# A change to a kernel

A Trainium2 kernel in Tile. Each change is traced through the code before it is run; then its result is given, and at the end why.

## The inputs

From the reference program:

~~~python
D_MODEL = 1024
BATCH = 1
SEQ = 512
DEPTH = 2
DEC_BATCH = 8
DEC_SEQ = 16
PAST_LEN = 512
CHUNK = 64
Q_BLOCK = 128
EPS = 1e-6
A_CHUNK = 128
A_GROUPS = 4
A_GROUP_DIM = 128
A_HALF = A_GROUPS * A_GROUP_DIM
B_HEADS = 8
B_KV_HEADS = 2
B_HEAD_DIM = 64
B_TOPK_MAX = 256
IDX_HEADS = 8
IDX_DIM = 32
C_HEADS = 8
C_HEAD_DIM = 64
N_BRANCH = 3
D_FF = ((8 * D_MODEL // 3 + 255) // 256) * 256
PLE_DIM = 256
IN_COLS = (2 * A_HALF + (B_HEADS + 2 * B_KV_HEADS) * B_HEAD_DIM + IDX_HEADS * IDX_DIM + IDX_DIM
           + IDX_HEADS + 3 * C_HEADS * C_HEAD_DIM + N_BRANCH * D_MODEL)
kernel_name = 'hybrid_gmlp_dsa_stickbreak_stream_step'
_drawn_inputs = setup_inputs
def setup_inputs(seed: int = 0) -> dict:
    key = jax.random.key(seed)
    ks = jax.random.split(key, 32)
    def nrm(k, shape, scale=1.0):
        return jax.random.normal(k, shape, jnp.float32) * scale
    def gain(k, shape):
        return 1.0 + nrm(k, shape, 0.01)
    return {
        'x_prompt': nrm(ks[0], (BATCH, SEQ, D_MODEL)),
        'x_sample': nrm(ks[1], (DEC_BATCH, DEC_SEQ, D_MODEL)),
        'cache_b_k': nrm(ks[2], (DEPTH, DEC_BATCH, PAST_LEN, B_KV_HEADS, B_HEAD_DIM)),
        'cache_b_v': nrm(ks[3], (DEPTH, DEC_BATCH, PAST_LEN, B_KV_HEADS, B_HEAD_DIM)),
        'cache_b_kidx': nrm(ks[4], (DEPTH, DEC_BATCH, PAST_LEN, IDX_DIM)),
        'cache_c_k': nrm(ks[5], (DEPTH, DEC_BATCH, PAST_LEN, C_HEADS, C_HEAD_DIM)),
        'cache_c_v': nrm(ks[6], (DEPTH, DEC_BATCH, PAST_LEN, C_HEADS, C_HEAD_DIM)),
        'p_prompt': nrm(ks[7], (DEPTH, BATCH, SEQ, PLE_DIM)),
        'p_sample': nrm(ks[8], (DEPTH, DEC_BATCH, DEC_SEQ, PLE_DIM)),
        'norm_mix': gain(ks[9], (DEPTH, D_MODEL)),
        'w_in': nrm(ks[10], (DEPTH, D_MODEL, IN_COLS), D_MODEL ** -0.5),
        'gate_bias': nrm(ks[11], (DEPTH, N_BRANCH * D_MODEL), 0.01),
        'a_vnorm': gain(ks[12], (DEPTH, A_HALF)),
        'a_ws': nrm(ks[13], (DEPTH, A_GROUPS, A_CHUNK, A_CHUNK), A_CHUNK ** -0.5),
        'a_bias': 1.0 + nrm(ks[14], (DEPTH, A_GROUPS, A_CHUNK), 0.1),
        'b_qnorm': gain(ks[15], (DEPTH, B_HEAD_DIM)),
        'b_knorm': gain(ks[16], (DEPTH, B_HEAD_DIM)),
        'w_br_a': nrm(ks[17], (DEPTH, A_HALF, D_MODEL), A_HALF ** -0.5),
        'w_br_b': nrm(ks[18], (DEPTH, B_HEADS * B_HEAD_DIM, D_MODEL), (B_HEADS * B_HEAD_DIM) ** -0.5),
        'w_br_c': nrm(ks[19], (DEPTH, C_HEADS * C_HEAD_DIM, D_MODEL), (C_HEADS * C_HEAD_DIM) ** -0.5),
        'w_out': nrm(ks[20], (DEPTH, D_MODEL, D_MODEL), D_MODEL ** -0.5),
        'norm_ffn': gain(ks[21], (DEPTH, D_MODEL)),
        'w_ffn_in': nrm(ks[22], (DEPTH, D_MODEL, 2 * D_FF), D_MODEL ** -0.5),
        'w_ffn_out': nrm(ks[23], (DEPTH, D_FF, D_MODEL), D_FF ** -0.5),
        'norm_ple': gain(ks[24], (DEPTH, D_MODEL)),
        'w_ple_gate': nrm(ks[25], (DEPTH, D_MODEL, D_MODEL), D_MODEL ** -0.5),
        'w_ple_proj': nrm(ks[26], (DEPTH, PLE_DIM, D_MODEL), PLE_DIM ** -0.5),
    }
def setup_inputs(seed=0):
    import zlib
    import numpy as np
    out = dict(_drawn_inputs(seed))
    spreads = {}
    factors = {'norm_mix': 4.291,
     'gate_bias': 8.0,
     'a_vnorm': 5.789,
     'b_qnorm': 8.0,
     'b_knorm': 5.454,
     'norm_ffn': 5.736,
     'norm_ple': 8.0}
    for name, (base, spread) in spreads.items():
        noise = np.random.default_rng([zlib.crc32(name.encode()), seed]).standard_normal(out[name].shape)
        drawn = base * np.exp(spread * noise) if base else spread * noise
        out[name] = __import__('jax').numpy.asarray(drawn.astype(out[name].dtype))
    for name, factor in factors.items():
        out[name] = (out[name] * factor).astype(out[name].dtype)
    return out
~~~

## The kernel

This version passes the check below. Parts that the changes do not touch are left out, as marked.

~~~python
from contextlib import ExitStack
import numpy as np
import concourse.bass as bass
import concourse.bacc as bacc
import concourse.tile as tile
from concourse import mybir
F32 = mybir.dt.float32
F32R = mybir.dt.float32r
BF = mybir.dt.bfloat16
U32 = mybir.dt.uint32
AF = mybir.ActivationFunctionType
OP = mybir.AluOpType
AX = mybir.AxisListType
PSUM = bass.MemoryType.PSUM
L = 2
D = 1024
NP, NS = 512, 128
NT = NP + NS
HN = NT // 2
KD = D // 128
# ... lines 21 to 23 left out
PAST = 512
NW = 312
N_IQ, N_IK, N_IW, N_CV, N_BV, N_ALL = 0, 256, 288, 296, 808, 936
NK = PAST + 16
NB = 8
# ... lines 29 to 35 left out
for _n, _w in (("au", 512), ("av", 512), ("bq", 512), ("bk", 128), ("bv", 128), ("iq", 256), ("ik", 32), ("iw", 8),
               ("cq", 512), ("ck", 512), ("cv", 512), ("ga", 1024), ("gb", 1024), ("gc", 1024)):
    COL[_n] = _o
    _o += _w
def _cols(name, first, n):
    return np.arange(COL[name] + first, COL[name] + first + n)
def _bq_cols(j):
    return np.concatenate([_cols("bq", 64 * j, 64), _cols("bq", 64 * (j + 4), 64)])
def _br_b_rows():
    return np.concatenate([np.r_[64 * j:64 * j + 64, 64 * (j + 4):64 * (j + 4) + 64] for j in range(4)])
def _chunk(w, ks, cols):
    return [(w, k, cols) for k in ks]
def layer_units():
    units = []
    def full(name, arg, w, cols):
        units.append((name, arg, [_chunk(w, range(KD), cols)]))
    def av(j):
        c = _cols("av", 256 * j, 256)
        units.append(("av", j, [_chunk("w_in", range(0, 4), c), _chunk("w_in", range(4, 8), c)]))
    def branch(b, c):
        ch = [_chunk("w_in", range(KD), _cols("g" + b, 128 * c, 128))]
        if c % 2 == 0:
            ch.append([("w_br_" + b, k, np.arange(128 * e, 128 * e + 128)) for e in (c, c + 1) for k in range(4)])
        units.append(("merge_" + b, c, ch))
    nb = np.concatenate([_cols("iq", 0, 256), _cols("ik", 0, 32), _cols("iw", 0, 8), _cols("cv", 0, 512), _cols("bv", 0, 128)])
# ... lines 61 to 73 stand in the diff
        branch("a", 2 * j)
        branch("a", 2 * j + 1)
    for b in "cb":
        for c in range(KD):
            branch(b, c)
    for c in range(KD):
        full("out", c, "w_out", np.arange(128 * c, 128 * c + 128))
    m0 = 0
    for gi, n in enumerate(FGROUPS):
        for m in range(n):
            lo = 128 * (m0 + m)
            units.append(("ffn", (gi, m), [_chunk("w_ffn_in", range(KD), np.arange(lo, lo + 128)),
                                          _chunk("w_ffn_in", range(KD), np.arange(DFF + lo, DFF + lo + 128))]))
        for c in range(KD):
            units.append(("ffo", (gi, c), [_chunk("w_ffn_out", range(m0, m0 + n), np.arange(128 * c, 128 * c + 128))]))
        m0 += n
    for c in range(KD):
        ch = [_chunk("w_ple_gate", range(KD), np.arange(128 * c, 128 * c + 128))]
        if c % 4 == 0:
            ch.append([("w_ple_proj", k, np.arange(128 * e, 128 * e + 128)) for e in range(c, c + 4) for k in range(2)])
        units.append(("ple", c, ch))
# ... lines 95 to 99 left out
C_ID, C_CM, C_ADM, C_CMS, C_T, C_BO, C_IND, C_PAR, C_N = 0, 128, 256, 384, 400, 416, 418, 426, 442
G_MIX, G_FFN, G_PLE, G_BIAS, G_Q, G_K, G_N = 0, 8, 16, 24, 48, 49, 50
def constants():
# ... lines 103 to 109 left out
    c[:, C_T:C_T + 16] = (p % 16)[:, None] == t[None, :]
    c[:64, C_BO] = 1.0
    c[64:, C_BO + 1] = 1.0
    c[:, C_IND:C_IND + 8] = (p // 16)[:, None] == np.arange(8)[None, :]
# ... lines 114 to 116 left out
    e = np.zeros((128, NB, 128), np.float32)
    for b in range(NB):
        e[:, b, :] = (p[:, None] // 16 == b) & same
    return c, e.reshape(128, NB * 128)
ND, NQ, NTP, NKV = 4, 1, 2, 5
RATE_I, RATE_B, RATE_C = 6, 8, 4
def body(tc, A):
    nc = tc.nc
    with ExitStack() as ex:
        cst = ex.enter_context(tc.tile_pool(name="cst", bufs=1))
        big = ex.enter_context(tc.tile_pool(name="big", bufs=1))
        wp = ex.enter_context(tc.tile_pool(name="wp", bufs=3))
        wk = ex.enter_context(tc.tile_pool(name="wk", bufs=2))
        sm = ex.enter_context(tc.tile_pool(name="sm", bufs=4))
        ps = ex.enter_context(tc.tile_pool(name="ps", bufs=1, space=PSUM))
        K = Net(tc, A, cst, big, wp, wk, sm, ps)
        for l in range(L):
            K.layer(l)
class Net:
    def __init__(self, tc, A, cst, big, wp, wk, sm, ps):
        nc = tc.nc
        self.tc, self.nc, self.A = tc, nc, A
        self.cst, self.big, self.wp, self.wk, self.sm, self.ps = cst, big, wp, wk, sm, ps
        self.con = con = cst.tile([128, C_N], F32, name="con")
        nc.gpsimd.dma_start(con, A["con"])
        self.ident = con[:, C_ID:C_ID + 128]
        self.cmask = con[:, C_CM:C_CM + 128]
        self.adm = con[:, C_ADM:C_ADM + 128]
        self.gcol = []
        for l in range(L):
            g = cst.tile([128, G_N], F32, name=f"gcol{l}")
            nc.gpsimd.dma_start(g, A["cols"][l])
            self.gcol.append(g)
        self.ones = cst.tile([128, 1], F32, name="ones")
        nc.vector.memset(self.ones, 1.0)
        self.zero = cst.tile([128, 1], F32, name="zero")
# ... lines 153 to 161 stand in the diff
        for k in range(KD):
            if k in (0, 3, 6):
                self.load_chunk()
            nc.sync.dma_start(self.x[:, k], A["xT"][:, k])
    def load_chunk(self):
        nc, i = self.nc, self.n_loaded
        self.n_loaded += 1
        w = CHW[i % NCH]
        raw = self.wp.tile([128, 1024], F32, tag="raw", name=f"raw{i}", bufs=2)
        nc.sync.dma_start(raw[:, :w], self.A["w"][i // NCH, i % NCH, :, :w])
        hi = self.wp.tile([128, 1024], F32R, tag="hi", name=f"hi{i}")
        lo = self.wp.tile([128, 1024], F32R, tag="lo", name=f"lo{i}")
        nc.scalar.activation(hi[:, :w], raw[:, :w], AF.Copy)
        nc.vector.tensor_tensor(lo[:, :w], raw[:, :w], hi[:, :w].bitcast(F32), op=OP.subtract)
        self.ready.append((hi, lo))
# ... lines 177 to 180 left out
    def rows(self, ch, first, n, rh, rl, both=False):
        nc = self.nc
        pt = [self.ps.tile([128, 512], F32, tag="d", name="pd", bufs=ND) for _ in range(2)]
        hi, lo = ch
        def one(h, k):
            sl = slice(HN * h, HN * h + HN)
            ws = slice(128 * (first + k), 128 * (first + k) + 128)
            for i, (a, b) in enumerate(((hi, rh), (hi, rl), (lo, rh))):
                nc.tensor.matmul(pt[h][:, :HN], a[:, ws], b[:, k, sl], start=(k == 0 and i == 0), stop=(k == n - 1 and i == 2))
        for u in range(2 * n):
            one(u % 2, u // 2) if both else one(u // n, u % n)
        return pt
    def token_tiles(self, ch, width, spec, xh, xl):
        nc = self.nc
        for t in range(5):
            pt = self.ps.tile([128, 512], F32, tag="d", name="pn", bufs=ND)
            i = 0
            for (hi, lo), ks in zip(ch, spec):
                for kk, k in enumerate(ks):
                    ws = slice(width * kk, width * kk + width)
                    xt = slice(128 * t, 128 * t + 128)
                    for a, b in ((xh, hi), (xl, hi), (xh, lo)):
                        nc.tensor.matmul(pt[:, :width], a[:, k, xt], b[:, ws], start=(i == 0), stop=(i == 3 * KD - 1))
                        i += 1
            yield t, pt
    def split(self, hi, lo, src):
        self.nc.scalar.activation(hi, src, AF.Copy)
        self.nc.vector.tensor_tensor(lo, src, hi.bitcast(F32), op=OP.subtract)
# ... lines 209 to 211 left out
        return self.ps.tile([128, 512], F32, tag="tp", name=name, bufs=NTP)
    def qk2(self, name):
        return self.ps.tile([128, 2, 512], F32, tag="qk", name=name, bufs=NQ)
    def norm(self, x, g0):
        nc, gl = self.nc, self.gl
        xh = self.big.tile([128, KD, NT], F32R, tag="xh", name="xh")
        xl = self.big.tile([128, KD, NT], F32R, tag="xl", name="xl")
        acc = self.wk.tile([128, NT], F32, tag="t", name="nacc")
        for k in range(KD):
            sq = acc if k == 0 else self.wk.tile([128, NT], F32, tag="t2", name="nsq", bufs=1)
            g = gl[:, g0 + k:g0 + k + 1]
            nc.scalar.activation(xh[:, k], x[:, k], AF.Copy, scale=g)
            nc.vector.scalar_tensor_tensor(xl[:, k], x[:, k], g, xh[:, k].bitcast(F32), op0=OP.mult, op1=OP.subtract)
            nc.scalar.activation(sq, x[:, k], AF.Square)
            if k:
                nc.vector.tensor_tensor(acc, acc, sq, op=OP.add)
# ... lines 228 to 231 left out
        nc.vector.tensor_scalar(rsc, cs[:, :5], 1.0 / D, EPS, op0=OP.mult, op1=OP.add)
        nc.gpsimd.tensor_tensor(rsc, rsc, self.half[:, :5], op=OP.pow)
        rs = self.wk.tile([128, NT], F32, tag="rs", name="rs", bufs=1)
        b0, b1 = self.spread(lambda t: rsc[:, t:t + 1].to_broadcast([128, 128]))
        nc.scalar.activation(rs[:, :512], b0, AF.Copy)
        nc.scalar.activation(rs[:, 512:], b1[:, :128], AF.Copy)
# ... lines 238 to 245 left out
    def scaled(self, pt, dst, n0=0):
        for h in range(2):
            sl = slice(HN * h, HN * h + HN)
            self.nc.vector.tensor_tensor(dst[:, sl], pt[h][:, :HN], self.rs[:, sl], op=OP.mult)
    def prompt_part(self, pt, dst, mul=1.0):
        rs = self.rs
        for p, sl in ((pt[0][:, :HN], slice(0, HN)), (pt[1][:, :NP - HN], slice(HN, NP))):
            self.nc.vector.scalar_tensor_tensor(dst[:, sl], p, mul, rs[:, sl], op0=OP.mult, op1=OP.mult)
    def layer(self, l):
        self.l, self.gl = l, self.gcol[l]
        self.S = S = {}
        self.si, self.sc, self.fresh, self.done = [], [], [], set()
        self.mh = self.norm(self.x, G_MIX)
        if l:
            for k in range(KD):
# ... lines 261 to 268 stand in the diff
                phase = ExitStack()
                self.at = phase.enter_context(self.tc.tile_pool(name=f"ff{l}", bufs=2))
            ch = [self.next_chunk() for _ in chunks]
            fresh, self.fresh = self.fresh, []
            getattr(self, "u_" + name)(arg, ch)
            for q, g in fresh:
                q.append(g)
            self.advance(self.si, RATE_I if "is" not in self.done else RATE_B)
# ... lines 277 to 288 stand in the diff
                cost -= next(q[0][1])
            except StopIteration:
                self.done.add(q.pop(0)[0])
    def until(self, q, name):
        while name not in self.done:
            if not q:
                q += [g for p, g in self.fresh if p is q]
                self.fresh = [f for f in self.fresh if f[0] is not q]
            self.advance(q, 1)
    def u_nb(self, j, ch):
        nc, S, A, l = self.nc, self.S, self.A, self.l
        if j == 0:
            ib = self.at.tile([128, 5 * NW + 1152], F32, tag="oh", name="ib", bufs=1)
            S["nat"] = ib[:, 0:5 * NW].rearrange("p (t n) -> p t n", t=5)
            S["iqbd"] = ib[:, 5 * NW:5 * NW + 1024].rearrange("p (j b n) -> p j b n", j=2, b=NB)
# ... lines 304 to 306 left out
            S["kst"] = ir[:, 0:512]
# ... lines 308 to 311 left out
        for t, pt in self.token_tiles(ch, NW, (range(0, 3), range(3, 6), range(6, 8)), *self.mh):
            if j == 0:
                o = S["nat"][:, t]
            elif t < 4:
                o = self.wk.tile([128, NW], F32, tag="t2", name="nbt", bufs=1)
            else:
                o = v4[:, c0 - N_CV:c0 - N_CV + NW]
            nc.scalar.activation(o, pt[:, :NW], AF.Copy, scale=self.rsc[:, t:t + 1])
            nc.gpsimd.dma_start(A["o_nb"][l, t, :, c0:c0 + NW], o)
        if j == 0:
            nc.gpsimd.tensor_copy(v4[:, 0:NW - N_CV], S["nat"][:, 4, N_CV:NW])
            self.fresh.append((self.si, ("ip", self.index_prompt())))
            self.fresh.append((self.si, ("is", self.index_sample())))
    def vpair(self, first):
        vt = self.at.tile([128, 4, 128], F32, tag="vp", name="vp")
        self.nc.gpsimd.dma_start(vt, self.A["o_nb"][self.l, 0:4, :, first:first + 128].rearrange("t p n -> p t n"))
        return vt
    def u_av(self, j, ch):
        nc, S, l = self.nc, self.S, self.l
        if j == 0:
            va = self.big.tile([128, 5120], F32, tag="m20", name="va")
            S["v"] = va[:, :2560].rearrange("p (t n) -> p t n", t=5)
            S["au"] = va[:, 2560:].rearrange("p (g n) -> p g n", g=4)
            S["vss"] = self.sm.tile([128, 2, 5], F32, tag="vss", name="vss", bufs=1)
        v, vss = S["v"], S["vss"]
        for t, pt in self.token_tiles(ch, 256, (range(0, 4), range(4, 8)), *self.mh):
            cs = slice(256 * j, 256 * j + 256)
            nc.scalar.activation(v[:, t, cs], pt[:, :256], AF.Gelu_apprx_tanh, scale=self.rsc[:, t:t + 1])
            sq = self.wk.tile([128, 256], F32, tag="t2", name="vsq", bufs=1)
            nc.scalar.activation(sq, v[:, t, cs], AF.Square, accum_out=vss[:, j, t:t + 1])
# ... lines 342 to 350 stand in the diff
            nc.vector.tensor_tensor(rv, vss[:, 0], vss[:, 1], op=OP.add)
            nc.vector.tensor_scalar(rv, rv, 1.0 / 512, EPS, op0=OP.mult, op1=OP.add)
            nc.gpsimd.tensor_tensor(rv, rv, self.half[:, :5], op=OP.pow)
            for t in range(5):
                nc.vector.scalar_tensor_tensor(v[:, t], v[:, t], rv[:, t:t + 1], vg, op0=OP.mult, op1=OP.mult)
            nc.gpsimd.dma_start(self.A["o_av"][l], v[:, 4])
    def u_au(self, g, ch):
        nc, S = self.nc, self.S
        pt = self.rows(ch[0], 0, KD, *self.mh)
        au = S["au"][:, g]
        self.scaled(pt, au)
        nc.scalar.activation(au, au, AF.Gelu_apprx_tanh)
        v, ws, bias = S["v"], S["ws"], S["bias"]
        p0, p1 = self.tp("gm0"), self.tp("gm1")
        gs = slice(128 * g, 128 * g + 128)
# ... lines 366 to 368 left out
        t = self.wk.tile([128, NT], F32, tag="t", name="gmt")
        nc.vector.tensor_tensor(t[:, :NP].rearrange("p (c i) -> p c i", c=4), p0.rearrange("p (c i) -> p c i", c=4),
                                bias[:, g][:, None, :].to_broadcast([128, 4, 128]), op=OP.add)
        nc.vector.tensor_tensor(t[:, NP:].rearrange("p (b i) -> p b i", b=NB),
                                p1[:, :128].rearrange("p (b i) -> p b i", b=NB),
                                bias[:, g, 0:16][:, None, :].to_broadcast([128, NB, 16]), op=OP.add)
        nc.vector.tensor_tensor(au, t, au, op=OP.mult)
    def bdt(self, tag):
        t = self.at.tile([128, 1024], F32, tag=tag, name=tag, bufs=1)
        self.nc.gpsimd.memset(t, 0.0)
        return t
    def u_cq(self, j, ch):
        nc, S, rs = self.nc, self.S, self.rs
        if j == 0:
            S["cqbd"] = self.bdt("cqbd").rearrange("p (j b n) -> p j b n", j=4, b=NB)
            S["cks"] = self.at.tile([128, 4, 128], F32, tag="cks", name="cks", bufs=1)
# ... lines 385 to 407 stand in the diff
        nc = self.nc
        cs = self.tp("hcs")
        for t in range(5):
            nc.tensor.matmul(cs[:, 2 * t:2 * t + 2], sq[:, 128 * t:128 * t + 128], self.con[:, C_BO:C_BO + 2],
                             start=True, stop=True)
        r = self.sm.tile([128, 10], F32, tag="hr", name="hr")
        nc.vector.tensor_scalar(r, cs[:, :10], 1.0 / div, EPS * 64 / div, op0=OP.mult, op1=OP.add)
        nc.gpsimd.tensor_tensor(dst, r.rearrange("p (t s) -> p t s", s=2),
                                self.half[:, :10].rearrange("p (t s) -> p t s", s=2), op=OP.pow)
    def u_bk(self, j, ch):
        nc, S, l, gl = self.nc, self.S, self.l, self.gl
        pt = self.rows(ch[0], 0, KD, *self.mh)
        z = self.at.tile([128, NT], F32, tag="l", name="bkz", bufs=3)
        self.scaled(pt, z)
        sq = self.wk.tile([128, NT], F32, tag="t2", name="hsq", bufs=1)
        nc.scalar.activation(sq, z, AF.Square)
        r = self.sm.tile([128, 5, 2], F32, tag="rk", name="rk", bufs=1)
        self.head_rms(sq, r, 64)
        self.fresh.append((self.si, ("bk", self.key_norm(z, r))))
    def key_norm(self, z, r):
        nc, S, l, gl = self.nc, self.S, self.l, self.gl
        rb = self.at.tile([128, 5, 2, 64], F32, tag="l", name="hrb", bufs=3)
# ... lines 430 to 443 stand in the diff
        if j == 0:
            S["bqbd"] = self.bdt("bqbd").rearrange("p (b n) -> p b n", b=NB)
            S["bvp"] = self.vpair(N_BV)
            S["rq"] = self.sm.tile([128, 5, 4, 2], F32, tag="rq", name="rq", bufs=1)
# ... lines 448 to 454 stand in the diff
        for s in range(2):
            sl = slice(64 * s, 64 * s + 64)
            o = 64 * s + 16 * j
            nc.vector.tensor_scalar(S["bqbd"][sl, :, o:o + 16], zs[sl].rearrange("p (b t) -> p b t", b=NB),
                                    gl[sl, G_Q:G_Q + 1], None, op0=OP.mult)
        sq = self.wk.tile([128, NT], F32, tag="t2", name="hsq", bufs=1)
# ... lines 461 to 467 stand in the diff
        nc = self.nc
        o = [self.at.tile([128, 4, NT], F32R, tag=t, name=t + br, bufs=1) for t in ("oh", "ol")]
        for j in range(4):
            if br == "a":
                src = self.S["au"][:, j]
            else:
                src = self.wk.tile([128, NT], F32, tag="t", name="ot")
                nc.gpsimd.dma_start(src, self.A["s_o" + br][self.l, :, j])
            self.split(o[0][:, j], o[1][:, j], src)
        self.S["o"] = o
    def merge(self, br, c, ch):
        nc, S = self.nc, self.S
        pt = self.rows(ch[0], 0, KD, *self.mh)
        g = self.wk.tile([128, NT], F32, tag="t", name="gt")
        self.scaled(pt, g)
        gi = G_BIAS + 8 * "abc".index(br) + c
        nc.scalar.activation(g, g, AF.Sigmoid, bias=self.gl[:, gi:gi + 1])
        if c == 0:
            if br == "a":
                self.until(self.si, "is")
            if br == "c":
                self.until(self.sc, "cs")
            if br == "b":
                self.until(self.si, "bs")
            self.branch_in(br)
            if br == "a":
                S["mg"] = self.big.tile([128, KD, NT], F32, tag="m20", name="mg")
# ... lines 495 to 498 left out
        for h in range(2):
            sl = slice(HN * h, HN * h + HN)
            if br == "a":
                nc.vector.tensor_tensor(mg[:, c, sl], pb[h][:, :HN], g[:, sl], op=OP.mult)
            else:
                nc.vector.tensor_tensor(g[:, sl], pb[h][:, :HN], g[:, sl], op=OP.mult)
                nc.vector.tensor_tensor(mg[:, c, sl], mg[:, c, sl], g[:, sl], op=OP.add)
# ... lines 506 to 511 left out
    def u_out(self, c, ch):
        S = self.S
        if c == 0:
            mh = self.big.tile([128, KD, NT], F32R, tag="xh", name="mh")
            ml = self.big.tile([128, KD, NT], F32R, tag="xl", name="ml")
# ... lines 517 to 519 left out
            S["x"] = self.big.tile([128, KD, NT], F32, tag="m20", name="x")
            src = self.A["xs"] if self.l else self.A["xT"]
# ... lines 522 to 524 left out
    def addx(self, c, pt):
        x = self.S["x"]
        for h in range(2):
            sl = slice(HN * h, HN * h + HN)
            self.nc.vector.tensor_tensor(x[:, c, sl], x[:, c, sl], pt[h][:, :HN], op=OP.add)
    def u_ffn(self, a, ch):
        nc, S = self.nc, self.S
# ... lines 532 to 535 left out
        if m == 0:
            S["mid"] = [self.at.tile([128, KD, NT], F32R, tag=t, name="mid", bufs=1) for t in ("mid0", "mid1")]
        pg = self.rows(ch[0], 0, KD, *S["fx"], both=first)
        g = self.wk.tile([128, NT], F32, tag="t", name="fg")
# ... lines 540 to 542 left out
        u = self.wk.tile([128, NT], F32, tag="t2", name="fu", bufs=1)
# ... lines 544 to 549 left out
    def u_ple(self, c, ch):
        nc, S, l = self.nc, self.S, self.l
# ... lines 552 to 567 left out
        for h in range(2):
            sl = slice(HN * h, HN * h + HN)
# ... lines 570 to 582 left out
    def index_prompt(self):
        nc, S, wk = self.nc, self.S, self.wk
        nat, kst, qst, iqbd, ikr = S["nat"], S["kst"], S["qst"], S["iqbd"], S["ikr"]
# ... lines 586 to 599 left out
        for i in range(1, 4):
# ... lines 601 to 604 left out
            for hh in range(2):
# ... lines 606 to 608 left out
                qs = qst[:, 4 * hh:4 * hh + 4].rearrange("p h n -> p (h n)")
# ... lines 610 to 612 left out
            sc = self.at.tile([128, NK], F32, tag="sc", name="sc", bufs=1)
            for hp in range(4):
                qk = self.qk2("ix")
# ... lines 616 to 648 left out
        for j in range(2):
            for r in range(4):
                sl = slice(32 * r, 32 * r + 32)
# ... lines 652 to 654 left out
    def index_sample(self):
        nc, S, wk, l = self.nc, self.S, self.wk, self.l
        iqbd, ikr, iws = S["iqbd"], S["ikr"], S["iws"]
        sc = self.at.tile([128, NK], F32, tag="sc", name="scs", bufs=1)
        for b in range(NB):
            kx = self.at.tile([128, NK], F32, tag="kv", name="kx", bufs=NKV)
            nc.gpsimd.dma_start(kx[:, :PAST], self.A["kidx"][l, b])
            nc.gpsimd.tensor_copy(kx[:, PAST:], ikr[:, 16 * b:16 * b + 16])
            qk = self.qk2("ixs")
            for hf in range(2):
                for j in range(2):
                    nc.tensor.matmul(qk[64 * j:64 * j + 64, hf, :264], iqbd[:, j, b], kx[:, 264 * hf:264 * hf + 264],
                                     start=True, stop=True)
            r = self.at.tile([128, 2, 264], F32, tag="l", name="ixsr", bufs=3)
            nc.scalar.activation(r, qk[:, :, :264], AF.Relu)
            pr = slice(32 * (b // 2), 32 * (b // 2) + 32)
            if b % 2 == 0:
                r0 = r
            else:
                for hf in range(2):
                    p = self.tp("is")
                    for k, rr in ((0, r0), (1, r)):
                        nc.tensor.matmul(p[pr, :264], iws[:, k, pr], rr[:, hf], start=(k == 0), stop=(k == 1))
                    nc.scalar.activation(sc[pr, 264 * hf:264 * hf + 264], p[pr, :264], AF.Copy)
            yield 1
        k = TOPK_S
        while k > 0:
            self.topk(sc, NK, min(k, 32))
            k -= 32
            yield 4
        mbs = self.at.tile([128, NK], BF, tag="mbs", name="mbs", bufs=1)
        nc.vector.tensor_scalar(mbs, sc, TAKEN, NEG, op0=OP.not_equal, op1=OP.mult)
        S["mbs"] = mbs
        yield 1
    def turn(self, src, nt):
        nc = self.nc
        wT = self.at.tile([128, 5, 128], F32, tag="wT", name="wT")
        n4 = min(nt, 4)
        p = self.tp("tpw")
        for k in range(n4):
            self.transpose(p[:, 128 * k:128 * k + 128], src(k))
        nc.scalar.activation(wT[:, :n4], p[:, :128 * n4].rearrange("p (k n) -> p k n", n=128), AF.Copy)
        if nt > 4:
            p2 = self.tp("tpw2")
            self.transpose(p2[:, :128], src(4))
            nc.vector.tensor_copy(wT[:, 4], p2[:, :128])
        return wT
    def av_prompt(self, w, vt, o, j, i):
        nc = self.nc
        av = self.tp("av")
        for s in range(2):
            wT = self.turn(lambda k: w[:, s, 128 * k:128 * k + 128], i + 1)
            sl = slice(64 * s, 64 * s + 64)
            for k in range(i + 1):
                nc.tensor.matmul(av[sl, :128], vt[:, k, sl], wT[:, k], start=(k == 0), stop=(k == i))
        ot = self.at.tile([128, 128], F32, tag="os", name="ots", bufs=3)
        nc.vector.tensor_copy(ot, av[:, :128])
        nc.gpsimd.dma_start(o[:, j, 128 * i:128 * i + 128], ot)
    def out_sample(self, av, o, b, order):
        nc = self.nc
        at = self.at.tile([128, 128], F32, tag="os", name="at", bufs=3)
        nc.scalar.activation(at, av[:, :128], AF.Copy)
# ... lines 717 to 720 left out
        for s in range(2):
            sl = slice(64 * s, 64 * s + 64)
            nc.vector.tensor_copy(ot[sl], pv[sl, s])
        nc.gpsimd.dma_start(o[:, :, NP + 16 * b:NP + 16 * b + 16], ot)
    def suffix_product(self, a, n):
        r = a[:, n - 1::-1]
        self.nc.vector.tensor_tensor_scan(r, r, self.zero.to_broadcast([128, n]), 1.0, op0=OP.mult, op1=OP.add)
    def stick_prompt(self, j, q, k):
        nc, wk = self.nc, self.wk
        o = self.A["s_oc"][self.l]
        vt = self.vpair(N_CV + 128 * j)
        for i in range(4):
# ... lines 733 to 740 stand in the diff
                                    self.cmask[:, None, :].to_broadcast([128, 2, 128]), op=OP.add)
            nc.gpsimd.memset(g[:, :, n:n + 1], 1.0)
            nc.scalar.activation(g[:, :, :n], qk[:, :, :n], AF.Sigmoid, scale=-1.0)
            nc.scalar.activation(w[:, :, :n], qk[:, :, :n], AF.Sigmoid)
            yield 2
            for s in range(2):
                self.suffix_product(g[:, s], n)
            nc.vector.tensor_tensor(w[:, :, :n], w[:, :, :n], g[:, :, 1:n + 1], op=OP.mult)
            yield 1
# ... lines 750 to 756 stand in the diff
            bs = slice(16 * b, 16 * b + 16)
            kc = []
            for j in range(4):
                t = self.at.tile([128, NK], F32, tag="kv", name="kc", bufs=NKV)
                nc.gpsimd.dma_start(t[:, :PAST], self.A["c_k"][l, b, :, j])
                nc.gpsimd.tensor_copy(t[:, PAST:], cks[:, j, bs])
                kc.append(t)
            qk = self.qk2("czs")
            for hf in range(2):
                for j in range(4):
                    nc.tensor.matmul(qk[32 * j:32 * j + 32, hf, :264], cqbd[:, j, b], kc[j][:, 264 * hf:264 * hf + 264],
                                     start=True, stop=True)
            g = self.at.tile([128, NK + 1], F32, tag="g", name="cgs")
            w = self.at.tile([128, NK], F32, tag="l", name="cws", bufs=3)
            nc.vector.tensor_tensor(qk[:, 1, 248:264], qk[:, 1, 248:264], self.con[:, C_CMS:C_CMS + 16], op=OP.add)
            nc.gpsimd.memset(g[:, NK:], 1.0)
            nc.scalar.activation(g[:, :NK].rearrange("p (h n) -> p h n", h=2), qk[:, :, :264], AF.Sigmoid, scale=-1.0)
# ... lines 774 to 783 stand in the diff
                    vc = self.at.tile([128, NK], F32, tag="kv", name="vc", bufs=NKV)
                    nc.gpsimd.dma_start(vc[:, :512], self.A["c_v"][l, b, k])
                else:
                    vc = v4
                for j in range(4):
                    js = slice(32 * j, 32 * j + 32)
                    nc.tensor.matmul(av[js, :128], wT[:, k, js], vc[:, 128 * j:128 * j + 128], start=(k == 0), stop=(k == 4))
            self.out_sample(av, o, b, "p (j s t) -> p s j t")
            yield 2
    def dsa_prompt(self, j, q):
        nc, S, wk = self.nc, self.S, self.wk
        o = self.A["s_ob"][self.l]
        vt, k, rq = S["bvp"], S["bk"], S["rq"]
        for i in range(4):
            n = 128 * (i + 1)
            qk = self.qk2("bl")
# ... lines 800 to 807 stand in the diff
            nc.vector.tensor_scalar(st[:, 1], st[:, 0], -1.0, None, op0=OP.mult)
            for s in range(2):
                nc.scalar.activation(lg[:, s], lg[:, s], AF.Exp, bias=st[:, 1, s:s + 1], accum_out=st[:, 2, s:s + 1])
            nc.vector.reciprocal(st[:, 2], st[:, 2])
            for s in range(2):
                nc.vector.tensor_scalar(lg[:, s], lg[:, s], st[:, 2, s:s + 1], None, op0=OP.mult)
            yield 2
# ... lines 815 to 821 stand in the diff
        for s in range(2):
            nc.vector.tensor_tensor(ra[:, s], rq[:, 4, :, s][:, :, None].to_broadcast([128, 4, 16]),
                                    self.con[:, C_T:C_T + 16][:, None, :].to_broadcast([128, 4, 16]), op=OP.mult)
        p = self.tp("r2")
        nc.tensor.matmul(p[:, :8], ra.rearrange("p s j t -> p (s j t)"), self.con[:, C_IND:C_IND + 8], start=True, stop=True)
        r2 = self.sm.tile([128, 8], F32, tag="r2", name="r2", bufs=1)
        nc.vector.tensor_copy(r2, p[:, :8])
        for b in range(NB):
            bs = slice(16 * b, 16 * b + 16)
            kb = self.at.tile([128, NK], F32, tag="kv", name="kb", bufs=NKV)
            nc.gpsimd.dma_start(kb[:, :PAST], self.A["b_k"][l, b])
# ... lines 833 to 843 stand in the diff
            nc.vector.tensor_scalar(st[:, 1:2], st[:, 0:1], r2[:, b:b + 1], -1.0, op0=OP.mult, op1=OP.mult)
# ... lines 845 to 854 stand in the diff
                    sl = slice(64 * s, 64 * s + 64)
                    nc.tensor.matmul(av[sl, :128], wT[:, k, sl], vb[:, k] if k < 4 else v4[:, 512:], start=(k == 0), stop=(k == 4))
            self.out_sample(av, o, b, "p (s j t) -> p s j t")
            yield 2
def host(inputs):
    f = {k: np.asarray(v) for k, v in inputs.items()}
    a = {}
    x = np.concatenate([f["x_prompt"].reshape(NP, D), f["x_sample"].reshape(NS, D)], 0)
    a["xT"] = x.T.reshape(KD, 128, NT).transpose(1, 0, 2)
    p = np.concatenate([f["p_prompt"].reshape(L, NP, 256), f["p_sample"].reshape(L, NS, 256)], 1)
    a["pT"] = p.transpose(0, 2, 1).reshape(L, 2, 128, NT).transpose(0, 2, 1, 3)
    ws = {n: f[n] for n in ("w_in", "w_br_a", "w_br_b", "w_br_c", "w_out", "w_ffn_in", "w_ffn_out", "w_ple_gate", "w_ple_proj")}
# ... lines 867 to 886 left out
    for b in range(NB):
# ... lines 888 to 892 left out
    a["b_k"] = f["cache_b_k"].reshape(L, NB, PAST, 128).transpose(0, 1, 3, 2)
    a["b_v"] = f["cache_b_v"].reshape(L, NB, PAST, 128)
    a["c_k"] = f["cache_c_k"].reshape(L, NB, PAST, 4, 128).transpose(0, 1, 4, 3, 2)
    a["c_v"] = f["cache_c_v"].reshape(L, NB, 4, 128, 512)
    a["con"], a["esel"] = constants()
    return {k: np.ascontiguousarray(v) for k, v in a.items()}
OUT_SHAPES = {"o_y": (128, KD, NT), "o_bk": (L, 128, NT), "o_ck": (L, 4, 128, NT), "o_nb": (L, 5, 128, N_ALL),
              "o_av": (L, 128, 512)}
SCRATCH = {"xs": (128, KD, NT), "s_ob": (L, 128, 4, NT), "s_oc": (L, 128, 4, NT)}
def unpack(r):
    y = r["o_y"].transpose(2, 1, 0).reshape(NT, D)
    bk = r["o_bk"].transpose(0, 2, 1)
    ck = r["o_ck"].transpose(0, 3, 1, 2).reshape(L, NT, 512)
    nb = r["o_nb"].reshape(L, NT, N_ALL)
    kx, cv, bv = nb[:, :, N_IK:N_IW], nb[:, :, N_CV:N_BV], nb[:, :, N_BV:]
    def two(a, heads):
        w = a.shape[-1] // heads if heads else a.shape[-1]
        t = (heads, w) if heads else (w,)
        return (a[:, :NP].reshape(L, 1, NP, *t), a[:, NP:].reshape(L, NB, 16, *t))
    parts = [two(bk, 2), two(bv, 2), two(kx, 0), two(ck, 8), two(cv, 8)]
    out = (y[:NP].reshape(1, NP, D), y[NP:].reshape(NB, 16, D), *[q[0] for q in parts], *[q[1] for q in parts],
           r["o_av"].reshape(L, NB, 16, 512))
    return tuple(np.ascontiguousarray(o) for o in out)
def build(arrays):
    nc = bacc.Bacc("TRN2", target_bir_lowering=False, num_devices=1)
    A = {}
    for n, v in arrays.items():
        A[n] = nc.dram_tensor(n, v.shape, mybir.dt.from_np(v.dtype), kind="ExternalInput").ap()
    for n, s in OUT_SHAPES.items():
        A[n] = nc.dram_tensor(n, s, F32, kind="ExternalOutput").ap()
    for n, s in SCRATCH.items():
        A[n] = nc.dram_tensor(n, s, F32, kind="Internal").ap()
    with tile.TileContext(nc) as tc:
        body(tc, A)
# ... lines 927 to 933 left out
~~~

## The check

Each version is built for the chip and then run in the instruction-level simulator with its race detector on. The run must end, and the outputs must be finite and agree with the reference within bounds. A version can fail by a data race, a semaphore race, a deadlock, NaN or inf, wrong values, a read of memory that it has not written, or a refusal by the build. The simulator fills memory that was never written with NaN and refuses most reads of bytes that still belong to an earlier tile. Tile gives a tile its slot at its first write; tiles of one tag take their slots in the order in which the code first writes them, while other ready work may be reordered; a deadlock over slots is found when the kernel is built. The race detector takes semaphore waits and drains, with what follows from them, as order. Queue order serves between TensorE's matmuls and transposes, except in the row-tile case below; on another engine it does not order a compute instruction's write after an earlier compute instruction's read, whatever the distance. It also counts as data races, when nothing orders them, two engines on one PSUM bank and 32-partition quadrant, reads included; two matmuls from different row tiles of one tiling mode into one bank and quadrant; and two Pool instructions in which different Q7 cores both read or both write the same 16 partitions, the cores being counted from each operand's start partition. A wait on an engine's compute instruction covers its earlier compute instructions. Most reads of SBUF or PSUM bytes last written under another tensor's name are refused, padding included.

## Change 1, to the kernel above

~~~diff
--- before.py
+++ after.py
@@ -61,13 +61,14 @@
     for j in range(3):
         c = nb[NW * j:NW * j + NW]
         units.append(("nb", j, [_chunk("w_in", r, c) for r in (range(0, 3), range(3, 6), range(6, 8))]))
+    def au(j):
+        full("au", j, "w_in", _cols("au", 128 * j, 128))
+    between = [[av, (0, 1)], [au, (0, 1)], [au, (2, 3)], [None, ()]]
     for j in range(4):
         full("cq", j, "w_in", _cols("cq", 128 * j, 128))
         full("ck", j, "w_in", _cols("ck", 128 * j, 128))
-        if j < 2:
-            av(j)
-    for j in range(4):
-        full("au", j, "w_in", _cols("au", 128 * j, 128))
+        for g in between[j][1]:
+            between[j][0](g)
     full("bk", 0, "w_in", _cols("bk", 0, 128))
     for j in range(4):
         full("bq", j, "w_in", _bq_cols(j))
@@ -153,9 +154,6 @@
         nc.vector.memset(self.zero, 0.0)
         self.half = cst.tile([128, 16], F32, name="half")
         nc.vector.memset(self.half, -0.5)
-        self.wnz = cst.tile([128, NB, 128], F32, name="wnz")
-        nc.gpsimd.memset(self.wnz, 0.0)
-        self.esel = None
         self.n_loaded = 0
         self.ready = []
         self.x = big.tile([128, KD, NT], F32, tag="m20", name="x0")
@@ -261,8 +259,6 @@
                 self.nc.gpsimd.dma_start(self.A["xs"][:, k], self.x[:, k])
         phase = ExitStack()
         self.at = phase.enter_context(self.tc.tile_pool(name=f"at{l}", bufs=2))
-        if l == 0:
-            self.consts_late()
         for name, arg, chunks in UNITS:
             if name == "ffn" and arg == (0, 0):
                 phase.close()
@@ -277,12 +273,16 @@
             self.advance(self.sc, RATE_C)
         phase.close()
         self.x = S["x"]
-    def consts_late(self):
-        nc = self.nc
-        self.esel = self.cst.tile([128, NB, 128], BF, name="esel")
-        est = self.at.tile([128, NB * 128], F32, tag="l", name="est", bufs=3)
-        nc.gpsimd.dma_start(est, self.A["esel"])
-        nc.gpsimd.tensor_copy(self.esel.rearrange("p b n -> p (b n)"), est)
+    def new_keys(self):
+        t = self.at.tile([128, 128], F32, tag="wz", name="wz")
+        self.nc.gpsimd.memset(t, 0.0)
+        return t
+    def batch_rows(self, b):
+        t = self.at.tile([128, 8, 16], BF, tag="es", name="es")
+        nc, con = self.nc, self.con
+        nc.gpsimd.tensor_scalar(t, con[:, C_T:C_T + 16][:, None, :].to_broadcast([128, 8, 16]),
+                                con[:, C_IND + b:C_IND + b + 1], None, op0=OP.mult)
+        return t.rearrange("p h t -> p (h t)")
     def advance(self, q, cost):
         while q and cost > 0:
             try:
@@ -342,9 +342,9 @@
         if j == 1:
             ws = self.at.tile([128, 2, 4, 128], F32, tag="bqbd", name="ws", bufs=1)
             nc.gpsimd.dma_start(ws.rearrange("p a g n -> p (a g n)"), self.A["gm"][l, :, 0:1024])
-            bias = self.at.tile([128, 4, 128], F32, tag="bq", name="gbias")
+            bias = self.at.tile([128, 4, 128], F32, tag="bkl", name="gbias", bufs=1)
             nc.gpsimd.dma_start(bias.rearrange("p g n -> p (g n)"), self.A["gm"][l, :, 1024:1536])
-            vg = self.at.tile([128, 512], F32, tag="bq", name="vgain")
+            vg = self.wk.tile([128, 512], F32, tag="t2", name="vgain", bufs=1)
             nc.gpsimd.dma_start(vg, self.A["gm"][l, :, 1536:2048])
             S["ws"], S["bias"] = ws, bias
             rv = self.sm.tile([128, 5], F32, tag="rv", name="rv", bufs=1)
@@ -385,23 +385,50 @@
         pt = self.rows(ch[0], 0, KD, *self.mh, both=(j == 0))
         if j > 1:
             self.until(self.sc, ("c", j - 2))
-        q = self.at.tile([128, NP], F32, tag="cq", name="cqt")
-        self.prompt_part(pt, q, 0.125)
+        z = self.wk.tile([128, NT], F32, tag="t", name="cqz")
+        self.prompt_part(pt, z, 0.125)
+        S["cq"] = self.stack_q(z)
         for s in range(2):
             sl = slice(64 * s, 64 * s + 64)
             nc.vector.scalar_tensor_tensor(S["cqbd"][sl, j, :, 16 * s:16 * s + 16],
                                            pt[1][sl, NP - HN:HN].rearrange("p (b t) -> p b t", b=NB), 0.125,
                                            rs[sl, NP:].rearrange("p (b t) -> p b t", b=NB), op0=OP.mult, op1=OP.mult)
-        S["cq"] = q
+    def stack_q(self, z):
+        nc = self.nc
+        q = self.at.tile([128, 2, NP], F32R, tag="qs", name="qs")
+        for s in range(2):
+            a, b = slice(64 * s, 64 * s + 64), slice(64 - 64 * s, 128 - 64 * s)
+            nc.scalar.activation(q[a, s], z[a, :NP], AF.Copy)
+            nc.vector.tensor_tensor(q[b, s], z[a, :NP], q[a, s].bitcast(F32), op=OP.subtract)
+        return q
+    def stack_k(self, z, tag):
+        nc = self.nc
+        k = self.at.tile([128, 2, NP], F32R, tag=tag + "ks", name="ks", bufs=1)
+        kl = self.at.tile([128, NP], F32R, tag=tag + "kl", name="kl", bufs=1)
+        for s in range(2):
+            a, b = slice(64 * s, 64 * s + 64), slice(64 - 64 * s, 128 - 64 * s)
+            nc.scalar.activation(k[a, s], z[a, :NP], AF.Copy)
+            nc.gpsimd.tensor_copy(k[b, s], z[a, :NP])
+            nc.vector.tensor_tensor(kl[a], z[a, :NP], k[a, s].bitcast(F32), op=OP.subtract)
+        return k, kl
+    def logits(self, out, q, k, i, s, n):
+        ks, kl = k
+        n = max(n, 256)
+        a = slice(64 * s, 64 * s + 64)
+        qs = slice(128 * i, 128 * i + 128)
+        self.nc.tensor.matmul(out[:, :n], q[:, s, qs], ks[:, s, :n], start=True, stop=False)
+        self.nc.tensor.matmul(out[:, :n], q[a, s, qs], kl[a, :n], start=False, stop=True)
     def u_ck(self, j, ch):
         nc, S, rs, l = self.nc, self.S, self.rs, self.l
         pt = self.rows(ch[0], 0, KD, *self.mh)
-        k = self.at.tile([128, NP], F32, tag="ck", name="ckt")
+        if j > 0:
+            self.until(self.sc, ("c", j - 1))
+        k = self.wk.tile([128, NT], F32, tag="t", name="ckz")[:, :NP]
         self.prompt_part(pt, k)
         nc.vector.tensor_tensor(S["cks"][:, j], pt[1][:, NP - HN:HN], rs[:, NP:], op=OP.mult)
         nc.gpsimd.dma_start(self.A["o_ck"][l, j, :, :NP], k)
         nc.gpsimd.dma_start(self.A["o_ck"][l, j, :, NP:], S["cks"][:, j])
-        self.fresh.append((self.sc, (("c", j), self.stick_prompt(j, S["cq"], k))))
+        self.fresh.append((self.sc, (("c", j), self.stick_prompt(j, S["cq"], self.stack_k(k, "c")))))
         if j == 3:
             self.fresh.append((self.sc, ("cs", self.stick_sample())))
     def head_rms(self, sq, dst, div):
@@ -430,14 +457,14 @@
         nc.gpsimd.tensor_copy(rb.rearrange("p t s d -> p (t s) d"),
                               r.rearrange("p t s -> p (t s)")[:, :, None].to_broadcast([128, 10, 64]))
         b0, b1 = self.spread(lambda t: rb[:, t].rearrange("p s d -> p (s d)"))
-        k = self.at.tile([128, NP], F32, tag="bk", name="bkt", bufs=1)
         ks = self.at.tile([128, NS], F32, tag="bks", name="bks", bufs=1)
         nc.vector.scalar_tensor_tensor(z[:, :NP], z[:, :NP], gl[:, G_K:G_K + 1], b0, op0=OP.mult, op1=OP.mult)
         nc.vector.scalar_tensor_tensor(ks, z[:, NP:], gl[:, G_K:G_K + 1], b1[:, :128], op0=OP.mult, op1=OP.mult)
+        k = rb.rearrange("p t s d -> p (t s d)")[:, :NP]
         nc.vector.tensor_scalar(k, z[:, :NP], gl[:, G_Q:G_Q + 1], None, op0=OP.mult)
         nc.gpsimd.dma_start(self.A["o_bk"][l, :, :NP], z[:, :NP])
         nc.gpsimd.dma_start(self.A["o_bk"][l, :, NP:], ks)
-        S["bk"], S["bks"] = k, ks
+        S["bk"], S["bks"] = self.stack_k(k, "b"), ks
         yield 1
     def u_bq(self, j, ch):
         nc, S, rs, gl = self.nc, self.S, self.rs, self.gl
@@ -448,7 +475,7 @@
         pt = self.rows(ch[0], 0, KD, *self.mh)
         if j > 1:
             self.until(self.si, ("b", j - 2))
-        q = self.at.tile([128, NP], F32, tag="bq", name="bqt")
+        q = self.wk.tile([128, NT], F32, tag="t", name="bqz")[:, :NP]
         self.prompt_part(pt, q)
         zs = self.at.tile([128, NS], F32, tag="zs", name="zs", bufs=1)
         nc.vector.tensor_tensor(zs, pt[1][:, NP - HN:HN], rs[:, NP:], op=OP.mult)
@@ -461,7 +488,7 @@
         nc.scalar.activation(sq[:, :NP], q, AF.Square)
         nc.scalar.activation(sq[:, NP:], zs, AF.Square)
         self.head_rms(sq, S["rq"][:, :, j], 1)
-        self.fresh.append((self.si, (("b", j), self.dsa_prompt(j, q))))
+        self.fresh.append((self.si, (("b", j), self.dsa_prompt(j, self.stack_q(q)))))
         if j == 3:
             self.fresh.append((self.si, ("bs", self.dsa_sample())))
     def branch_in(self, br):
@@ -733,8 +760,7 @@
             n = 128 * (i + 1)
             qk = self.qk2("cz")
             for s in range(2):
-                sl = slice(64 * s, 64 * s + 64)
-                nc.tensor.matmul(qk[:, s, :n], q[sl, 128 * i:128 * i + 128], k[sl, :n], start=True, stop=True)
+                self.logits(qk[:, s], q, k, i, s, n)
             g = self.at.tile([128, 2, 513], F32, tag="g", name="cg")
             w = self.at.tile([128, 2, 512], F32, tag="l", name="cw", bufs=3)
             nc.vector.tensor_tensor(qk[:, :, n - 128:n], qk[:, :, n - 128:n],
@@ -750,7 +776,7 @@
             self.av_prompt(w, vt, o, j, i)
             yield 1
     def stick_sample(self):
-        nc, S, wk, l, wnz = self.nc, self.S, self.wk, self.l, self.wnz
+        nc, S, wk, l = self.nc, self.S, self.wk, self.l
         o = self.A["s_oc"][l]
         cqbd, cks, v4 = S["cqbd"], S["cks"], S["v4"]
         for b in range(NB):
@@ -774,10 +800,11 @@
             nc.scalar.activation(w.rearrange("p (h n) -> p h n", h=2), qk[:, :, :264], AF.Sigmoid)
             yield 2
             self.suffix_product(g, NK)
-            nc.vector.tensor_tensor(wnz[:, b, bs], w[:, PAST:], g[:, PAST + 1:], op=OP.mult)
+            wz = self.new_keys()
+            nc.vector.tensor_tensor(wz[:, bs], w[:, PAST:], g[:, PAST + 1:], op=OP.mult)
             nc.vector.tensor_tensor(w[:, :PAST], w[:, :PAST], g[:, 1:PAST + 1], op=OP.mult)
             yield 1
-            wT = self.turn(lambda k: w[:, 128 * k:128 * k + 128] if k < 4 else wnz[:, b], 5)
+            wT = self.turn(lambda k: w[:, 128 * k:128 * k + 128] if k < 4 else wz, 5)
             av = self.tp("avs")
             for k in range(5):
                 if k < 4:
@@ -800,8 +827,7 @@
             lg = self.at.tile([128, 2, 512], F32, tag="l", name="blg", bufs=3)[:, :, :n]
             st = self.sm.tile([128, 3, 2], F32, tag="st", name="st")
             for s in range(2):
-                sl = slice(64 * s, 64 * s + 64)
-                nc.tensor.matmul(qk[:, s, :n], q[sl, 128 * i:128 * i + 128], k[sl, :n], start=True, stop=True)
+                self.logits(qk[:, s], q, k, i, s, n)
             for s in range(2):
                 nc.vector.tensor_tensor_reduce(out=lg[:, s], in0=qk[:, s, :n], in1=S["mb"][i], scale=rq[:, i, j, s:s + 1],
                                                scalar=INADM, op0=OP.add, op1=OP.max, accum_out=st[:, 0, s:s + 1])
@@ -815,7 +841,7 @@
             self.av_prompt(lg, vt, o, j, i)
             yield 2
     def dsa_sample(self):
-        nc, S, wk, l, wnz = self.nc, self.S, self.wk, self.l, self.wnz
+        nc, S, wk, l = self.nc, self.S, self.wk, self.l
         o = self.A["s_ob"][l]
         bqbd, bks, mbs, v4, rq = S["bqbd"], S["bks"], S["mbs"], S["v4"], S["rq"]
         ra = self.at.tile([128, 2, 4, 16], F32, tag="os", name="ra", bufs=3)
@@ -833,11 +859,12 @@
             nc.gpsimd.tensor_copy(kb[:, PAST:], bks[:, bs])
             vb = self.at.tile([128, 4, 128], F32, tag="kv", name="vbs", bufs=NKV)
             nc.gpsimd.dma_start(vb, self.A["b_v"][l, b].rearrange("(k p) n -> p k n", p=128))
+            es = self.batch_rows(b)
             qk = self.qk2("bls")
             for hf in range(2):
                 hs = slice(264 * hf, 264 * hf + 264)
                 nc.tensor.matmul(qk[:, hf, :264], bqbd[:, b], kb[:, hs], start=True, stop=False)
-                nc.tensor.matmul(qk[:, hf, :264], self.esel[:, b], mbs[:, hs], start=False, stop=True)
+                nc.tensor.matmul(qk[:, hf, :264], es, mbs[:, hs], start=False, stop=True)
             st = self.sm.tile([128, 3], F32, tag="st", name="sts")
             lg = self.at.tile([128, NK], F32, tag="l", name="blgs", bufs=3)
             nc.vector.tensor_reduce(st[:, 0:1], qk[:, :, :264], axis=AX.XY, op=OP.max)
@@ -845,10 +872,11 @@
             nc.scalar.activation(lg.rearrange("p (h n) -> p h n", h=2), qk[:, :, :264], AF.Exp, bias=st[:, 1:2],
                                  scale=r2[:, b:b + 1], accum_out=st[:, 2:3])
             nc.vector.reciprocal(st[:, 2:3], st[:, 2:3])
-            nc.vector.tensor_scalar(wnz[:, b, bs], lg[:, PAST:], st[:, 2:3], None, op0=OP.mult)
+            wz = self.new_keys()
+            nc.vector.tensor_scalar(wz[:, bs], lg[:, PAST:], st[:, 2:3], None, op0=OP.mult)
             nc.vector.tensor_scalar(lg[:, :PAST], lg[:, :PAST], st[:, 2:3], None, op0=OP.mult)
             yield 2
-            wT = self.turn(lambda k: lg[:, 128 * k:128 * k + 128] if k < 4 else wnz[:, b], 5)
+            wT = self.turn(lambda k: lg[:, 128 * k:128 * k + 128] if k < 4 else wz, 5)
             av = self.tp("avb")
             for k in range(5):
                 for s in range(2):
~~~

### Trace

1. The diff, in order.
 - Unit order: `av(0)`, `av(1)` follow pair 0, and `au` units follow pairs 1 and 2.
 - `wnz`, `esel` and `consts_late` go. `new_keys` (tag "wz") and `batch_rows` (tag "es", BF) come in.
 - `gbias` moves to tag "bkl" and `vgain` to wk "t2".
 - `u_cq`: z goes in wk "t", and `stack_q` fills "qs" [128,2,512] F32R.
 - `stack_k` takes tags `tag + "ks"` and `tag + "kl"`, both bufs=1. `logits` issues two matmuls with n at least 256.
 - `u_ck` adds `until(("c", j-1))`, puts k in wk "t" and calls `stack_k(k, "c")`.
 - `key_norm`: k is a view of `rb`, then `stack_k(k, "b")`.
 - `u_bq`: q in wk "t", then `stack_q`.
 - `stick_prompt` and `dsa_prompt` call `logits`. The sample loops use `wz` and `es`.

2. Unit order. Is every state set before its use? `u_av(0)` sets `S["v"]`, `S["au"]`, and `u_av(1)` sets `ws` and `bias`, all after pair 0. `au(0)` comes after pair 1. The tile `ws` has tag "bqbd" and ends with `au(3)` after pair 2, while `u_bq(0)` claims that tag later. `gbias` in "bkl" (2 KiB) ends at `au(3)` too, before `stack_k(k, "b")` writes `kl`, because `bk` follows the four pairs. This order holds.

3. `vgain` in "t2", bufs=1. The preceding `vsq` tiles are read by their Square as output only, so they release at once. `vgain` is DMA-written, read in the five `scalar_tensor_tensor` calls, and released. No t2 tile is held across it in the printed code.

4. `new_keys`. Pool zeroes [128,128], Vector writes columns `bs`, and `turn(..., 5)` reads the whole tile. All 128 columns are written under this name on each trip. For b=0 the columns are 0:16 and for b=7 they are 112:128. `batch_rows(b)` gives (p//16==b) times (p%16==t) repeated over 8 groups. The old `esel` was (p//16==b) & same, and since `same` sits in a left-out line, equality rests on the index names. The scalar pointer is a [128,1] F32 and the 0/1 output is exact in BF.

5. `stack_q` arithmetic. For s=0, a=0:64 and b=64:128. Rows a hold hi(q) and rows b hold q−hi. `ks` has hi(k) on rows a and, on rows b, `tensor_copy` of z rounded into F32R. The 128-row matmul gives qhi·khi + qlo·khi, and the second adds qhi·klo on rows a. That is the three-term split. Both Vector inputs start on the same partition, which fits the Trainium skill's VectorE rule about two SBUF inputs starting in different quadrants; only the output is shifted.

6. `logits` bounds. i=0 has n=128, raised to 256: `ks[:, s, :256]` is written (512 columns) and the bank holds 512 floats. Softmax and sigmoid read only `:n`. i=1 gives 256 and i=3 gives 512. The pair for s uses bank s of the [128,2,512] tile. For s=0 the second matmul uses rows 0:64, for s=1 rows 64:128, in different banks. The first sets start=True and the second accumulates. Nothing wrong here.

7. Pool copies in `stack_k`. s=0 reads z[0:64] and writes k[64:128]; s=1 reads z[64:128] and writes k[0:64]. Each counts its cores 0 to 3 from its operand's start, and the two read disjoint partitions and write disjoint partitions. Closed between themselves.

8. Tags of `stack_k`. The line is `k = self.at.tile([128, 2, NP], F32R, tag=tag + "ks", name="ks", bufs=1)`. With tag "c" it is "cks". `u_cq` at j==0 still has `S["cks"] = self.at.tile([128, 4, 128], F32, tag="cks", name="cks", bufs=1)`. Same pool `self.at`, same tag, one slot. With tag "b" it is "bks", and `key_norm` has `ks = self.at.tile([128, NS], F32, tag="bks", name="bks", bufs=1)`. Do these lifetimes overlap?

9. First trip, j=0. `u_ck(0)` writes `S["cks"][:, 0]`, so the small tile takes the only "cks" slot. Then `stack_k` issues `nc.scalar.activation(k[a, s], ...)`, the first write of ks0, which needs that slot. The slot frees after every accessor of `S["cks"]`: the writes for j=0, 1, 2, 3, their DMAs to `o_ck`, and eight trips of `nc.gpsimd.tensor_copy(t[:, PAST:], cks[:, j, bs])` in `stick_sample`.

10. Could those accessors run before ks0 by reordering? In `stick_sample`, kc tiles come from "kv" with NKV=5. b=0 takes four and b=1 takes one, and more must wait for the b=0 matmuls into `qk2("czs")`. "qk" has NQ=1, and its tiles are first written in code order. The "cz" tile of `stick_prompt(0)` stands ahead of "czs", and its first matmul reads `ks[:, s, :n]`, which is ks0. So "czs" cannot be written, b=1's remaining copies cannot run, and `S["cks"]` keeps a pending reader.

11. A second chain, middle and last trips. wk "t" has two slots. ckz0 is read by `stack_k(0)` and is stuck. cqz1 passes (qs has two slots), ckz1 takes its slot and is stuck as well, since ks1 stands behind ks0. From the next "t" tile on, none can be written. In tag "d" (ND=4) the held `rows` results then pile up, so even the j=3 write into `S["cks"]` is not reached. Both chains return to ks0.

12. The "bks" case has the same form. `key_norm` writes the 128-column ks, then `stack_k(k, "b")` wants its slot, while `bks[:, bs]` is read in `dsa_sample` behind `dsa_prompt` matmuls that read the stacked keys. A second cycle.

13. Space. Freed: wnz 4 KiB, esel 2, cq 4, ck 4, bk 2, bq 4, which is 20. Added: qs 8, cks grows 2→4 (+2), ckl 2, bks 0.5→4 (+3.5), bkl 2, wz 1, es 0.5, which is 19. The total does not grow, so a space refusal does not come first.

14. Weighing. Steps 2 to 7 show no printed fault. Steps 9 to 12 give a cycle over the only "cks" slot that holds on every order the scheduler can choose: ks0 waits for the last read of `S["cks"]`, which waits for matmuls that read ks0. It should be reported at the build, before any value is computed, and the "bks" cycle stands behind it. The forecast is a deadlock over slots.

Verdict before the run: it deadlocks (chance of passing: 3 in 100).

### Result

The version deadlocked.

~~~text
DeadlockException: Deadlock detected!
Tile cg_1417 (needed by I-1420, InstMemset from kernel.py::768) is waiting for a slot of tag 'g' of pool 'at0' (bufs=2); all of that tag's slots are held by cg_1088, cg_1301.
Tile kx_2225 (needed by I-2226, InstDMACopy from kernel.py::688) is waiting for a slot of tag 'kv' of pool 'at0' (bufs=5); all of that tag's slots are held by kx_2159, kx_2169, kx_2187, kx_2197, kx_2215.
Tile bqbd_2764 (needed by I-2765, InstMemset from kernel.py::378) is waiting for a slot of tag 'bqbd' (without tag= or offset=, a tile's tag is its name) of pool 'at0' (bufs=1); all of that tag's slots are held by ws_1263.
Tile wz_3895 (needed by I-3896, InstMemset from kernel.py::278) is waiting for a slot of tag 'wz' (without tag= or offset=, a tile's tag is its name) of pool 'at0' (bufs=2); all of that tag's slots are held by wz_3415, wz_3650.
Tile es_5463 (needed by I-5464, InstTensorScalarPtr from kernel.py::283) is waiting for a slot of tag 'es' (without tag= or offset=, a tile's tag is its name) of pool 'at0' (bufs=2); all of that tag's slots are held by es_5271, es_5322.
Tile vp_2243 (needed by I-2244, InstDMACopy from kernel.py::327) is waiting for a slot of tag 'vp' (without tag= or offset=, a tile's tag is its name) of pool 'at0' (bufs=2); all of that tag's slots are held by vp_1081, vp_1680.
Tile ks_867 (needed by I-869, InstActivation from kernel.py::410) is waiting for a slot of tag 'cks' of pool 'at0' (bufs=1); all of that tag's slots are held by cks_726.
Tile pd_2094 (needed by I-2096, InstMatmult from kernel.py::187) is waiting for a slot of tag 'd' of pool 'ps' (bufs=4); all of that tag's slots are held by pd_1835, pd_1836, pd_1955, pd_1956.
Tile hi24_2275 (needed by I-2277, InstActivation from kernel.py::172) is waiting for a slot of tag 'hi' of pool 'wp' (bufs=3); all of that tag's slots are held by hi21_1831, hi22_1951, hi23_2090.
[cut]
~~~

## Trying a fix

Steps 8 to 10 found it: `ks_867` waits for tag 'cks', whose one slot `cks_726` holds. Step 12 names the same slip under "bks". The message is cut. Stacked keys need a tag of their own; one rename in `stack_k` mends both branches.

~~~diff
--- before.py
+++ after.py
@@ -404,5 +404,5 @@
     def stack_k(self, z, tag):
         nc = self.nc
-        k = self.at.tile([128, 2, NP], F32R, tag=tag + "ks", name="ks", bufs=1)
+        k = self.at.tile([128, 2, NP], F32R, tag=tag + "kst", name="ks", bufs=1)
         kl = self.at.tile([128, NP], F32R, tag=tag + "kl", name="kl", bufs=1)
         for s in range(2):
~~~

Tags "ckst" and "bkst" match no printed tag. `until` puts each pair's readers in the code before the next `stack_k("c")`, so that slot turns over. `gbias` leaves "bkl" before the b keys. The new risk is space: the change now adds 21.5 KiB per partition against 20 freed, so 1.5 KiB more than before, with the headroom partly in left-out lines. A hidden fault in the interleaved loops weighs less. Chance of passing: 73 in 100.

The patched version was refused by the build.

~~~text
ValueError: Not enough space for pool "at0" with 103.3125 kb per partition, max_allocated=0 in MemoryType.SB. There was 102.40625 kb per partition left
  Pool allocated at kernel.py:261
  line 959, in kernel: nc = build(arrays)
  line 954, in build: body(tc, A)
  line 126, in body: with ExitStack() as ex:
~~~

### A second try, on top of the first

The first try's cause does not show in the new message, which stops at an earlier fault: pool "at0" wants 103.3125 KiB per partition and 102.40625 are left, 0.90625 too few. The rename's extra 1.5 KiB brings that about. A repair must free 0.90625 KiB without a new wait that closes a cycle. The b branch's `kl` needs 2048 bytes. Tag "sc" has 2112, and `index_sample` ends its use with `mbs` before `key_norm` runs in the same queue `si`. `gbias` can then live in the 4 KiB slot "bkst", since `au(3)` reads it before `u_bk` is emitted. Tag "bkl" goes, and 2 KiB with it.

~~~diff
--- before.py
+++ after.py
@@ -343,5 +343,5 @@
             ws = self.at.tile([128, 2, 4, 128], F32, tag="bqbd", name="ws", bufs=1)
             nc.gpsimd.dma_start(ws.rearrange("p a g n -> p (a g n)"), self.A["gm"][l, :, 0:1024])
-            bias = self.at.tile([128, 4, 128], F32, tag="bkl", name="gbias", bufs=1)
+            bias = self.at.tile([128, 4, 128], F32, tag="bkst", name="gbias", bufs=1)
             nc.gpsimd.dma_start(bias.rearrange("p g n -> p (g n)"), self.A["gm"][l, :, 1024:1536])
             vg = self.wk.tile([128, 512], F32, tag="t2", name="vgain", bufs=1)
@@ -405,5 +405,5 @@
         nc = self.nc
         k = self.at.tile([128, 2, NP], F32R, tag=tag + "kst", name="ks", bufs=1)
-        kl = self.at.tile([128, NP], F32R, tag=tag + "kl", name="kl", bufs=1)
+        kl = self.at.tile([128, NP], F32R, tag={"b": "sc", "c": "ckl"}[tag], name="kl", bufs=1)
         for s in range(2):
             a, b = slice(64 * s, 64 * s + 64), slice(64 - 64 * s, 128 - 64 * s)
~~~

The pool falls to 101.3125 KiB, which fits in 102.40625. Both shared slots turn over in code order: the last reads of `sc` and `gbias` stand before the b keys are stacked. The remaining risks are a left-out later use of tag "sc", and the slots of "l", "wz" and "qs" in the interleaved loops, which no run has yet tested with this patch. The counts of live tiles in the printed code stay within their buffers. Chance of passing: 80 in 100.

The patched version passed the check.

The run confirms that the patched version passes the check; it was not run on a chip. It cures the fault. It gives up some freedom: the b branch's `kl` waits for the last read of `sc`, and its stacked keys for that of `gbias`. Try 2's "extra 1.5 KiB" is the whole change's net growth; the rename itself adds 2.5. The later use of "sc" was a guess at left-out lines, and neither tag move was run alone.

## Why change 1 failed

The deciding rule is Tile's: tiles of one tag share its slots, and a slot frees only after all accessors of the tile that holds it. Before the change, the prompt keys had the tags "ck" and "bk", apart from the sample keys' "cks" and "bks".

The first patch met a second rule: each tag takes its number of slots times its largest tile, and the sum must fit in what the other open pools leave. A tag of its own costs space that a shared one hid.

On a chip. The build stops while the instructions are being ordered, so no program exists and nothing reaches a chip.

The trace in hindsight. The forecast of a deadlock was right. Steps 8 and 9 decided it, with the "qk" order of step 10. Step 10 is false in "b=0 takes four and b=1 takes one": the message shows all five "kv" slots held by kx tiles of `index_sample`, so no kc tile holds one. The cycle through "qk" stands without that count.

Step 12's "bks" cycle follows from the code; it is not in the printed part of the message and was not run alone. The patched version does not have it, since its tag there is "bkst". Step 13 recounts to 20 KiB freed and 19 KiB added, but that sum rests on the shared tags. With separate ones the change adds 21.5 KiB, and the build refused that. Step 4 rested partly on the left-out definition of `same`; the patched version keeps `batch_rows`, which settles that doubt for the check.

To carry over. When a helper builds a pool tag by joining strings, write out every resulting tag and compare it with the existing tags of that pool; for a match, check whether a tile must wait for a slot whose holder still has an accessor that depends on the waiting tile. With `bufs=1` the second tile already waits; with more slots, count the tiles that are live together. Then count the pool's space again with the tags apart.
